# A change to a kernel

A Trainium2 kernel in raw Bass. Each change is traced through the code before it is run; then its result is given, and at the end why.

## The inputs

From the reference program:

~~~python
D_MODEL = 1024
BATCH = 1
SEQ = 256
DEPTH = 2
D_MIX = D_MODEL
D_FF = 2816
NSA_HEADS = 8
NSA_KV_GROUPS = 2
NSA_HEAD_DIM = 64
NSA_GROUP_SIZE = NSA_HEADS // NSA_KV_GROUPS
NSA_OUT = NSA_HEADS * NSA_HEAD_DIM
NSA_KV_DIM = NSA_KV_GROUPS * NSA_HEAD_DIM
CMP_BLOCK = 32
CMP_STRIDE = 16
SLC_BLOCK = 64
SLC_TOPK = 8
WINDOW = 512
Q_BLOCK = 128
POOL_WINDOWS = (2, 4, 8, 16)
POOL_GROUPS = 4
POOL_GROUP_DIM = 64
POOL_DIM = POOL_GROUPS * POOL_GROUP_DIM
GLA_HEADS = 4
GLA_KEY_DIM = 32
GLA_VAL_DIM = 64
GLA_GATE_RANK = 16
GLA_TAU = 16.0
GLA_CHUNK = 64
GLA_QK = GLA_HEADS * GLA_KEY_DIM
GLA_OUT = GLA_HEADS * GLA_VAL_DIM
IN_SPLITS = (NSA_OUT, NSA_KV_DIM, NSA_KV_DIM, NSA_KV_DIM, NSA_KV_DIM, NSA_KV_DIM, NSA_KV_DIM,
             3 * NSA_HEADS, POOL_DIM, GLA_QK, GLA_QK, GLA_OUT, GLA_GATE_RANK, GLA_OUT)
D_IN = NSA_OUT + 6 * NSA_KV_DIM + 3 * NSA_HEADS + POOL_DIM + 2 * GLA_QK + 2 * GLA_OUT + GLA_GATE_RANK
ALPHA = (2.0 * DEPTH) ** 0.25
LN_EPS = 1e-5
def setup_inputs(seed=0):
    out = dict(first_inputs(seed))
    for name, value in second_inputs(seed + 1).items():
        if name != "x":
            out[name + "_2"] = value
    return out
def setup_inputs(seed=0):
    import zlib
    import numpy as np
    out = dict(_drawn_inputs(seed))
    spreads = {}
    factors = {'cmp_pe': 3.684,
     'gla_ba': 3.363,
     'gla_norm_g': 3.501,
     'ada_b_2': 2.834,
     'ln_mix_b_2': 3.331,
     'ln_ffn_g_2': 8.388,
     'ln_ffn_b_2': 9.415,
     'mlstm_conv_b_2': 4.379,
     'mlstm_norm_w_2': 35.122,
     'mlstm_skip_2': 42.294,
     's5_lambda_re_2': 64.0,
     's5_lambda_im_2': 54.36,
     's5_b_re_2': 47.824,
     's5_b_im_2': 63.448,
     's5_c_re_2': 63.232,
     's5_c_im_2': 49.792,
     's5_log_dt_2': 40.752,
     's5_b_glu_2': 23.86,
     'ln_mix_g_2': 3.007}
    for name, (base, spread) in spreads.items():
        noise = np.random.default_rng([zlib.crc32(name.encode()), seed]).standard_normal(out[name].shape)
        drawn = base * np.exp(spread * noise) if base else spread * noise
        out[name] = __import__('jax').numpy.asarray(drawn.astype(out[name].dtype))
    for name, factor in factors.items():
        out[name] = (out[name] * factor).astype(out[name].dtype)
    return out
~~~

## The kernel

This version passes the check below. Parts that the changes do not touch are left out, as marked.

~~~python
from contextlib import ExitStack
import numpy as np
import concourse.bass as bass
from concourse import mybir
F32 = mybir.dt.float32
F32R = mybir.dt.float32r
U32 = mybir.dt.uint32
ALU = mybir.AluOpType
ACT = mybir.ActivationFunctionType
AX_X = mybir.AxisListType.X
P = 128
SEQ = 256
NT = SEQ // P
D = 1024
KD = D // P
DEPTH = 2
D_FF = 2816
CHUNK = 512
CHUNKS = [(c, min(CHUNK, D_FF - c)) for c in range(0, D_FF, CHUNK)]
NC = len(CHUNKS)
NG = NC * NT
FT = D_FF // P
ALPHA = (2.0 * DEPTH) ** 0.25
# ... lines 24 to 48 left out
def shape_constants():
# ... lines 50 to 53 left out
    parts["ident"] = (p == f)
    parts["ones"] = np.ones((P, P))
# ... lines 56 to 106 left out
    def after(self, name, rep=0):
# ... lines 108 to 110 left out
        self.slot, self.landed, self.over, self.before = slot, landed, over, before
class Ring:
# ... lines 113 to 123 left out
        before, self.over[slot] = self.over[slot], [over, over]
        return Panel(slot, self.landed[slot][0], over, [b for i, b in enumerate(before) if b is not None and b not in before[:i]])
    def take_place(self, place, over):
        slot, at = divmod(place, 2)
        self.landed[slot][at] += 16
        before, self.over[slot][at] = self.over[slot][at], over
# ... lines 130 to 132 left out
        self.place, self.landed, self.before = place, landed, before
TAIL = SLOTS
UP_HALVES = 4 * NC - 2
MOD_LATE = {UP_HALVES - 1: NC - 2, UP_HALVES + 1: NC - 1}
FFN_HALVES = UP_HALVES + FT // 2
# ... lines 138 to 140 left out
GATE_END = {(4 * c + 1 if c < NC - 1 else UP_HALVES - 2): c for c in range(NC)}
UP_END = {(4 * c + 3 if c < NC - 1 else UP_HALVES - 1): c for c in range(NC)}
# ... lines 143 to 146 left out
def build_program(nc, A, out, const_at, upto=None):
    stages = STAGES if upto is None else STAGES[:STAGES.index(upto) + 1]
    with ExitStack() as ctx:
        program(nc, A, out, const_at, stages, ctx)
def program(nc, A, out, const_at, stages, ctx):
    def sb(name, shape, dt=F32):
        return ctx.enter_context(nc.sbuf_tensor(name, shape, dt))
    def sem(name):
        return ctx.enter_context(nc.semaphore(name))
    psum = ctx.enter_context(nc.psum_tensor("psum", [P, 8, 512], F32))
    n_const = sum(n for _, n in const_at.values())
    consts = sb("consts", [P, n_const])
    def const(name):
        start, n = const_at[name]
        return consts[:, start:start + n]
    ident, ones = const("ident"), const("ones")
    x = sb("x", [P, NT, D])
    lnp = sb("lnp", [P, 3, D])
    bn = sb("bn", [P, NT, 2, 6])
    mv = sb("mv", [P, NT, 2])
    std = sb("std", [P, NT])
    rstd = sb("rstd", [P, NT])
    table_of = sb("table_of", [P, 1])
    eps = sb("eps", [P, 5])
    cols_a = sb("cols_a", [P, 120])
    cols_b = sb("cols_b", [P, 110])
    lam = sb("lam", [P, 96])
    pe_col = sb("pe_col", [P, DEPTH * 2, CMP_BLOCK])
    cond = sb("cond", [P, KD])
    w2bd = sb("w2bd", [P, DEPTH * 2, P])
    poolbd = sb("poolbd", [P, DEPTH * 2, P])
    gla_wa2 = sb("gla_wa2", [16, DEPTH, P])
    gla_norm = sb("gla_norm", [P, DEPTH, GLA_H * GLA_V])
# ... lines 180 to 186 stand in the diff
    token_of_slot = sb("token_of_slot", [P, 1], U32)
    x_dram = nc.dram_tensor("x_rows", [SEQ, D], F32, kind="Internal").ap()
    gate_dram = nc.dram_tensor("gate_rows", [4, D], F32, kind="Internal").ap()
    y_dram = nc.dram_tensor("y_rows", [(EXPERTS - 1) * P, D], F32, kind="Internal").ap()
    rows_clear = sb("rows_clear", [P, 1])
    row_of_token = sb("row_of_token", [P, 2, NT], U32)
    ARENA = 18480
    places = (("ring", [P, SLOTS, SLOT]), ("tail", [P, HALF]), ("xT", [P, KD, SEQ]), ("z", [P, NT, D]), ("arena", [P, ARENA]))
    with ExitStack() as named:
        ring, tail, xT, z, arena = (named.enter_context(nc.sbuf_tensor(n, shape, F32)) for n, shape in places)
    ring_r, tail_r, xT_r, z_r, arena_r = (sb(n + "_r", shape, F32R) for n, shape in places)
    class Carve:
        def __init__(self, start=0, end=ARENA, of=None):
            self.at, self.end, self.of = start, end, arena if of is None else of
        def take(self, *dims, parts=P):
            n = int(np.prod(dims))
            v = self.of[0:parts, self.at:self.at + n]
            self.at += n
            assert self.at <= self.end, (self.at, self.end)
            if len(dims) == 1:
                return v
            names = "abcd"[:len(dims)]
            return v.rearrange(f"p ({' '.join(names)}) -> p {' '.join(names)}", **dict(zip(names[1:], dims[1:])))
    cv = Carve()
    cols_a_nat = cv.take(P)
    cols_b_nat = cv.take(P)
    lam_nat = cv.take(P, parts=96)
    dt_nat = cv.take(2, parts=96)
    pe_nat = cv.take(DEPTH * 2, 2, HD, parts=CMP_BLOCK)
    ring_landed = [sem(f"ring_landed{i}") for i in range(SLOTS + 1)]
# ... lines 217 to 220 left out
    mix_params_landed, second_params_landed = sem("mix_params_landed"), sem("second_params_landed")
# ... lines 222 to 236 left out
    ada_ready, mod_done, mod_ready, gate_row_ready, gate_stored = (
        sem("ada_ready"), sem("mod_done"), sem("mod_ready"), sem("gate_row_ready"), sem("gate_stored"))
# ... lines 239 to 254 left out
    NPARAM, NMIX, NSECOND = [0], [0], [0]
# ... lines 256 to 289 left out
    def s5_pe_order():
        names = []
        for n in range(S5_UNITS + 1):
            k, odd = divmod(n, 2)
# ... lines 294 to 317 left out
    def s5_dve_order():
        names = ["angle0", "k_zero"]
        for n in range(S5_UNITS):
            k, odd = divmod(n, 2)
# ... lines 322 to 330 left out
    s5A = Events(sem("s5_act"), ["dt", "mag", "abs", "cos", "mag2"] + [f"bt{i}" for i in range(4)] + s5_act_order() +
                 ["ones", "bias", "up0", "up1", "up2", "gelu1", "xh1", "up3", "sig00", "sig01"] +
# ... lines 333 to 382 left out
    def landed_half(pn, e=None):
        slot, at = divmod(pn.place, 2)
        n = pn.landed if e is None else e * STRIDE["landed"][slot][at] + pn.landed
        return (ring_landed, half_landed)[at][slot], n
    def place(pn, of=None):
        slot, at = divmod(pn.place, 2)
# ... lines 389 to 394 left out
        for dst, src in pieces:
# ... lines 396 to 401 left out
    def rows(w):
        return w.rearrange("(k p) n -> p k n", p=P)
    cols_a_at = dict(conv_w=0, conv_b=64, norm_w=80, skip=96, s5_d=112)
    cols_b_at = dict(ada_b=0, c=96, pool_scale=104, gla_ba=108)
    def load_param(eng, sem_, count, dst, src):
        eng.dma_start(dst, src).then_inc(sem_, 16)
        count[0] += 16
    def start_sp(sp):
        sp.dma_start(ident, A["consts"][:, 0:P]).then_inc(consts_landed, 16)
        sp.dma_start(x[:, :, :], A["x"].rearrange("b (t p) d -> p (b t) d", p=P)).then_inc(x_landed, 16)
    def start_act(act):
        def load(dst, src):
            load_param(act, params_landed, NPARAM, dst, src)
        load(cols_b_nat[0:96, :], A["ada_b_2"].rearrange("l (r p) -> (l r) p", p=P))
        load(cols_b_nat[96:104, :], A["c_2"].rearrange("b (r p) -> (b r) p", p=P))
        load(cols_b_nat[104:108, :], A["pool_scale"].rearrange("l (r p) -> (l r) p", p=P))
        load(cols_b_nat[108:110, :], A["gla_ba"])
        load(cols_a_nat[0:64, :], A["mlstm_conv_w_2"].rearrange("l k (r p) -> (l k r) p", p=P))
        load(cols_a_nat[64:80, :], A["mlstm_conv_b_2"].rearrange("l (r p) -> (l r) p", p=P))
        load(cols_a_nat[80:96, :], A["mlstm_norm_w_2"].rearrange("l (r p) -> (l r) p", p=P))
        load(cols_a_nat[96:112, :], A["mlstm_skip_2"].rearrange("l (r p) -> (l r) p", p=P))
        load(cols_a_nat[112:120, :], A["s5_d_2"].rearrange("l (r p) -> (l r) p", p=P))
        load(lam_nat[0:32, :], A["s5_lambda_re_2"].rearrange("l (s g) p -> (l s) (g p)", g=2))
        load(lam_nat[32:64, :], A["s5_lambda_im_2"].rearrange("l (s g) p -> (l s) (g p)", g=2))
    def columns_sp(sp):
        def load(dst, src):
            load_param(sp, params_landed, NPARAM, dst, src)
        load(dt_nat[64:96, :], A["s5_log_dt_2"].rearrange("l (s g) -> (l s) g", g=2))
        for i in range(2):
            load(pe_nat[:, :, i, :], A["cmp_pe"].rearrange("l v j d -> j (l v) d"))
# ... lines 432 to 441 stand in the diff
            half = slice(i * HD, (i + 1) * HD)
            load(w2bd[half, :, half], A["cmp_w2"].rearrange("l v i o -> i (l v) o"))
            load(poolbd[half, :, half], A["pool_w"].rearrange("l (t h) i o -> h i (l t) o", h=2)[i])
        load(gla_wa2[:, :, :], A["gla_wa2"].rearrange("l r n -> r l n"))
        for l in range(DEPTH):
            load(gla_norm[:, l, :], A["gla_norm_g"][l].partition_broadcast(P))
    def second_params_sp(sp):
        def load(dst, src):
            load_param(sp, second_params_landed, NSECOND, dst, src)
        for i, name in enumerate(("mlstm_wq_2", "mlstm_wk_2", "mlstm_wv_2")):
            load(qkv_w[:, i, :, :], A[name][0].rearrange("(t n) i o -> (n i) t o", n=P // QKV_BLOCK))
        load(gate_w[:, :, :], rows(A["mlstm_w_gates_2"][0]))
        load(gate_b[:, :], A["mlstm_b_gates_2"][0].partition_broadcast(P))
        load(router[:, :, :], rows(A["moe_router_2"][0]))
    def columns_act(act):
        act.wait_ge(param_cols, 4)
        act.copy(cols_a[:, :], psum[:, 0, 0:120]).then_inc(param_ready, 1)
        act.copy(cols_b[:, :], psum[:, 1, 0:110]).then_inc(param_ready, 1)
        act.copy(lam[:, :], psum[:, 2, 0:96]).then_inc(param_ready, 1)
        act.copy(pe_col[:, :, :], psum[:, 3, 0:4 * CMP_BLOCK].rearrange("p (v j) -> p v j", v=4)).then_inc(param_ready, 1)
        act.wait_ge(param_ready, 4)
        act.activation(cond[:, :], cols_b[:, 96:104], ACT.Silu).then_inc(param_ready, 1)
    def start_pool(pool):
        pool.memset(w2bd[:, :, :], 0.0).then_inc(params_clear, 1)
        pool.memset(poolbd[:, :, :], 0.0).then_inc(params_clear, 1)
    def start_dve(dve):
        dve.memset(eps[:, 0:1], 4.0 * LN_EPS)
        dve.memset(eps[:, 1:2], LN_EPS)
        dve.memset(eps[:, 3:4], np.pi / 2)
        dve.memset(eps[:, 4:5], ROUND)
# ... lines 472 to 481 left out
    def columns_pe(pe):
        pe.wait_ge(params_landed, NPARAM[0])
        pe.wait_ge(param_rows, 2)
        pe.transpose(psum[:, 0, 0:120], cols_a_nat[0:120, :], ident[0:120, 0:120]).then_inc(param_cols, 1)
        pe.transpose(psum[:, 1, 0:110], cols_b_nat[0:110, :], ident[0:110, 0:110]).then_inc(param_cols, 1)
        pe.transpose(psum[:, 2, 0:96], lam_nat[:, :], ident[0:96, 0:96]).then_inc(param_cols, 1)
        for v in range(4):
            last = pe.transpose(psum[:, 3, v * CMP_BLOCK:(v + 1) * CMP_BLOCK],
                                pe_nat[:, v, :, :].rearrange("j a d -> j (a d)"), ident[0:CMP_BLOCK, 0:CMP_BLOCK])
        last.then_inc(param_cols, 1)
    def turn_x(pe, q, t):
        if q > 0:
            pe.wait_ge(x_ready, NT * (q - 1) + t + 1)
        for b in range(2):
            for k in range(4):
                last = pe.transpose(psum[:, 2 * t + b, k * P:(k + 1) * P],
                                    x[:, t, (4 * b + k) * P:(4 * b + k + 1) * P], ident)
# ... lines 499 to 506 left out
    def modulate(eng, q, i):
        l, w = divmod(q - 6, 2)
        t, b = divmod(i, 2)
        eng.wait_ge(x_turned, 4 * q + i + 1)
        for k in range(4):
            dst, src = xT[:, 4 * b + k, t * P:(t + 1) * P], psum[:, i, k * P:(k + 1) * P]
            scale, shift = (mod_col[:, l, 3 * w + v, 4 * b + k:4 * b + k + 1] for v in (1, 0))
            if eng is nc.scalar:
                last = eng.activation(dst, src, ACT.Identity, scale=scale, bias=shift)
# ... lines 516 to 518 left out
    def modulate_act(act, q, t):
        act.wait_ge(mod_ready, 24)
# ... lines 521 to 535 left out
        part = slice(t * P, (t + 1) * P)
        dve.wait_ge(xh_ready, NT * n + t + 1)
        dve.tensor_tensor(xT_r[:, :, part], xT[:, :, part], xh[:, t, :, :], ALU.subtract).then_inc(xl_ready, 2)
    def keep_busy(pe, at, times):
        for _ in range(times):
            pe.matmul(psum[:, at, :], ones, const("bands")[:, 0:512], start=True, stop=True)
    def wait_xT(pe, q):
        pe.wait_ge(xT_ready, 4 * q + 4)
    def ln_pool(pool, m):
# ... lines 545 to 553 left out
        pool.dma_start(lnp[:, 0, :], g.partition_broadcast(P)).then_inc(lnp_landed, 16)
        pool.dma_start(lnp[:, 1, :], b.partition_broadcast(P)).then_inc(lnp_landed, 16)
        if m >= 6:
            pool.wait_ge(gate_stored, 16 * 8)
            pool.dma_start(lnp[:, 2, :], gate_dram[m - 6].partition_broadcast(P)).then_inc(lnp_landed, 16)
    def lnp_count(m):
        return 16 * (2 * (m + 1) + max(0, m - 5))
    def ln_dve(dve, step, m, source, ready, between=None, measured=None, own=None):
# ... lines 562 to 565 left out
        def residual(t):
# ... lines 567 to 570 left out
            if m >= 6:
                dve.tensor_tensor(z[:, t, :], y, lnp[:, 2, :], ALU.mult).then_inc(*step.one())
# ... lines 573 to 583 left out
        def center(t):
            dve.scalar_tensor_tensor(z[:, t, :], z[:, t, :], mv[:, t, 0:1], lnp[:, 0, :], ALU.subtract,
                                     ALU.mult).then_inc(*step.one())
        def scale(t):
# ... lines 588 to 591 left out
            dve.scalar_tensor_tensor(x[:, t, :], z[:, t, :], rstd[:, t:t + 1], lnp[:, 1, :], ALU.mult,
# ... lines 593 to 604 left out
        if measured is not None:
            measured()
        dve.wait_ge(var_ready, NT * m + 2)
        center(1)
        scale(1)
    def ln_act(act, m, t):
        half = m in (0, 2, 3, 5)
        if m == 0 and t == 0:
            act.wait_ge(param_rows, 1)
        act.wait_ge(var_ready, NT * m + t + 1)
        act.activation(std[:, t:t + 1], mv[:, t, 1:2], ACT.Sqrt,
                       bias=eps[:, 0:1] if half else eps[:, 1:2]).then_inc(std_ready, 1)
    def acc(t, half=None):
        if half is None:
            return psum[:, 4 + 2 * t:6 + 2 * t, :].rearrange("p b n -> p (b n)")
        return psum[:, 4 + 2 * t + half, :]
    FFN_OF = {0: 0, 2: 1, 3: 2, 5: 3, 7: 4}
    cv = Carve(of=arena_r)
    hT = cv.take(FT, SEQ)
    hTl = cv.take(FT, SEQ)
    cv = Carve(cv.at)
    act_g = cv.take(2, CHUNK)
    h = cv.take(2, CHUNK)
    ada_acc = cv.take(CHUNK)
    ada_w = cv.take(2, KD, CHUNK // 2)
    ada_w_end = cv.at
    cv = Carve(ada_w_end - 2 * HALF)
    y_sum = cv.take(NT, D)
    y_end = cv.at
    late_gate = cv.take(NT, EXPERTS + 1)
# ... lines 635 to 641 stand in the diff
    hT_slots, hTl_slots = cv.take(FT, P), cv.take(FT, P)
    xg = cv.take(KD, P)
    xu = Carve(cv.at).take(KD, P)
    xgl = cv.take(KD, P)
    cv = Carve(cv.at)
    pick = cv.take(NT, P)
    spread = cv.take(NT, P)
    cv = Carve(cv.at, of=arena_r)
    scatter = cv.take(NT * P)
    y_part = cv.take(D)
    y_low = Carve(y_low_at, of=arena_r).take(D)
    y_rows = Carve(y_low_at).take(D)
    x_rows = Carve(y_low_at + D).take(D)
    y_scaled = x_rows
    class Pass:
        def __init__(self, key, tiles=NT, e=None):
            self.key, self.tiles, self.e = key, tiles, e
            self.n = key if isinstance(key, int) else None
            self.last = e == EXPERTS - 1 if isinstance(e, int) else False
            runs = key if e is None else e + 5
            self.halves = runs * FFN_HALVES
            self.first = key * NG if e is None else e * (NC * tiles) + 5 * NG
            self.hT, self.hTl = (hT, hTl) if tiles == NT else (hT_slots, hTl_slots)
        def next(self):
            return Pass(self.key, self.tiles, self.e + 1)
        def x_parts(self, k, t):
            if self.tiles == 1:
                return xg[:, k, :], xgl[:, k, :]
            return xh[:, t, k, :], xT_r[:, k, t * P:(t + 1) * P]
        def h_parts(self, f, t):
            return self.hT[:, f, t * P:(t + 1) * P], self.hTl[:, f, t * P:(t + 1) * P]
        def banks(self, c, t):
            b = 2 * self.tiles * ((c + 1) % 2) + 2 * t
            return psum[:, b, :], psum[:, b + 1, :]
        def groups(self, c):
            return self.first + self.tiles * (c + 1)
        def before(self, g, lag=2):
            v = self.first + (g - lag + 1)
            return v if not isinstance(v, int) or v > 0 else None
    def half_of(i):
        if i < UP_HALVES:
            c, j = divmod(i, 4)
            return ("g", c, j) if j < (2 if c < NC - 1 else 1) else ("u", c, j - (2 if c < NC - 1 else 1))
        return "d", 2 * (i - UP_HALVES), 0
    def ffn_sp(sp, key, wg, wu, wd, e=None):
        for i in range(FFN_HALVES):
            kind, c, j = half_of(i)
            if kind == "d":
                src = rows(wd)[:, c:c + 2, :]
            else:
                c0, w = CHUNKS[c]
                k = slice(j * KD // 2, (j + 1) * KD // 2) if c < NC - 1 else slice(0, KD)
                src = rows(wg if kind == "g" else wu)[:, k, c0:c0 + w]
            load_half(sp, PN[key, i], src, e)
            if (key, i) == (0, 3):
                columns_sp(sp)
            if (key, i) == (0, 5):
# ... lines 699 to 704 stand in the diff
            lhs, lhs_low = parts
            pe.matmul(dst, lhs_low, rhs, start=start, stop=False)
            pe.matmul(dst, lhs, rhs, start=False, stop=False)
            return pe.matmul(dst, lhs, rhs_low, start=False, stop=stop)
        def two(dst, parts, rhs, start):
            lhs, lhs_low = parts
            pe.matmul(dst, lhs_low, rhs, start=start, stop=False)
            return pe.matmul(dst, lhs, rhs, start=False, stop=False)
        def half_up(i):
            kind, c, j = half_of(i)
            low = place(PN[key, i], ring_r)
            w = CHUNKS[c][1]
            k0, nk = (4 * j, 4) if c < NC - 1 else (0, KD)
            is_gate = kind == "g"
            pe.wait_ge(upper_ready, r.halves + (i + 1))
            up_ = upper[i % UPPERS].rearrange("p (k n) -> p k n", n=w)
            low = low.rearrange("p (k n) -> p k n", n=w)
            if tiles == 1 and i < 2:
                dst = r.banks(c, 0)[0][:, 0:w]
                pe.wait_ge(xgh_ready, 2 * e + (i + 1))
                for k in range(nk):
                    pe.matmul(dst, r.x_parts(k0 + k, 0)[0], up_[:, k, :], start=k0 + k == 0, stop=False)
                pe.wait_ge(lower_ready, r.halves + (i + 1))
                for k in range(nk):
                    pe.matmul(dst, r.x_parts(k0 + k, 0)[0], low[:, k, :], start=False, stop=False)
                pe.wait_ge(xg_ready, 2 * e + (i + 1))
                for k in range(nk):
                    mm = pe.matmul(dst, r.x_parts(k0 + k, 0)[1], up_[:, k, :], start=False, stop=k0 + k == KD - 1)
                mm.then_inc(halves_used, 1)
                return
            for t in range(tiles):
                dst = r.banks(c, t)[0 if is_gate else 1][:, 0:w]
# ... lines 737 to 739 left out
            for t in range(tiles):
                dst = r.banks(c, t)[0 if is_gate else 1][:, 0:w]
# ... lines 742 to 744 left out
        def opening():
# ... lines 746 to 751 left out
            def products(i, t, x_part, w_parts, start=False, stop=False):
                dst = r.banks(0, t)[i // 2][:, 0:w]
# ... lines 754 to 819 left out
                pe.wait_ge(lower_ready, r.halves + (i + 1))
            else:
                pe.wait_ge(upper_ready, r.halves + (i + 1))
            up_ = upper[i % UPPERS].rearrange("p (f n) -> p f n", n=D)
            low = low.rearrange("p (f n) -> p f n", n=D)
            products = [(f, t, half) for f in (f0, f0 + 1) for t in range(tiles) for half in range(2)]
            if tiles == 1 and i == FFN_HALVES - 1:
                products.sort(key=lambda fth: fth[2])
            if tiles == NT and i == FFN_HALVES - 1:
                products.sort(key=lambda fth: fth[1])
            if not last_half:
                for f, t, half in products:
                    two(acc(t, half), r.h_parts(f, t), up_[:, f - f0, half * CHUNK:(half + 1) * CHUNK], f == 0)
                pe.wait_ge(lower_ready, r.halves + (i + 1))
                for f, t, half in products:
                    mm = pe.matmul(acc(t, half), r.h_parts(f, t)[0], low[:, f - f0, half * CHUNK:(half + 1) * CHUNK],
                                   start=False, stop=False)
                mm.then_inc(halves_used, 1)
                return
            for f, t, half in products:
                cols = slice(half * CHUNK, (half + 1) * CHUNK)
                mm = three(acc(t, half), r.h_parts(f, t), up_[:, f - f0, cols],
                           low[:, f - f0, cols], f == 0, f == FT - 1)
                if tiles == 1 and f == FT - 1 and half == 0:
                    mm.then_inc(half_done, 1)
            mm.then_inc(halves_used, 1)
        def turn(c):
            for t in range(tiles):
                g = tiles * c + t
                pe.wait_ge(h_ready, r.first + (g + 1))
                for f in range(CHUNKS[c][1] // P):
# ... lines 851 to 869 stand in the diff
                c = i // 4
                if tiles == NT and e is not None and c == 0:
                    pe.wait_ge(moe_added, e + 1)
                if c >= 2:
                    pe.wait_ge(hL_ready, r.groups(c - 2))
                    if has_mod:
                        pe.wait_ge(mod_ready, r.n * NC + c - 1)
# ... lines 877 to 884 stand in the diff
            elif r.n is not None and i >= FFN_HALVES - UPPERS:
                if i == FFN_HALVES - 1:
                    last_halves()
            else:
                (half_up if i < UP_HALVES else half_down)(i)
            if i in GATE_END and GATE_END[i] > 0 or i == UP_HALVES:
                c = GATE_END[i] - 1 if i in GATE_END else NC - 1
                turn(c)
                if has_mod and c < NC - 2:
                    mod(c)
            if has_mod and i in MOD_LATE:
                mod(MOD_LATE[i])
            if i == 3 and r.n == 0:
                columns_pe(pe)
                pe.wait_ge(param_ready, 4)
            if i == 4 * 2 + 3 and tiles == 1 and r.last:
                turn_spread(pe)
            if i == 4 * 3 + 1 and tiles == 1 and not r.last:
                index_pe(pe, e + 1)
            if i == UP_HALVES - 1 and tiles == 1:
                if not r.last:
                    turn_rows(pe, e + 1)
                pe.wait_ge(half_copied, 2 * e + 2)
        if has_mod:
            pe.wait_ge(mod_ready, (r.n + 1) * NC)
    def upper_act(act, r, i):
        act.wait_ge(*landed_half(PN[r.key, i], r.e))
        before = PN[r.key, "upper"][i // 2].before if r.e is None and i < UPPERS else []
        if before and before[0][0] is not halves_used:
            for b in before:
# ... lines 915 to 928 left out
    def ffn_act(act, r):
        tiles = r.tiles
        def silu(c):
            w = CHUNKS[c][1]
            for t in range(tiles):
# ... lines 934 to 939 left out
                act.activation(act_g[:, g % 2, 0:w], r.banks(c, t)[0][:, 0:w], ACT.Silu).then_inc(act_ready, 1)
        def copy_h(c):
            nf = CHUNKS[c][1] // P
            for t in range(tiles):
                act.wait_ge(h_turned, r.first + (tiles * c + t + 1))
                act.copy(r.hT[:, 4 * c:4 * c + nf, t * P:(t + 1) * P],
                         r.banks(c, t)[0][:, 0:nf * P].rearrange("p (f n) -> p f n", f=nf)).then_inc(hT_ready, 1)
        for i in range(FFN_HALVES):
# ... lines 948 to 960 left out
            if i == UP_HALVES + 1:
                copy_h(NC - 1)
# ... lines 963 to 968 left out
            if i in (UP_HALVES + 3, UP_HALVES + 4) and tiles == 1 and not r.last:
                gathered_act(act, r.e + 1, (i - UP_HALVES - 3,))
    def ffn_dve(dve, step, r):
        tiles = r.tiles
        def hidden(c):
# ... lines 974 to 976 left out
            for t in range(tiles):
                g = tiles * c + t
                v = r.before(g)
                if v is not None:
                    dve.wait_ge(h_turned, v)
                dve.wait_ge(act_ready, r.first + (g + 1))
                dve.tensor_tensor(h[:, g % 2, 0:w], act_g[:, g % 2, 0:w], r.banks(c, t)[1][:, 0:w], ALU.mult)\
                   .then_inc(h_ready, 1)
        def lower_h(c):
            nf = CHUNKS[c][1] // P
            for t in range(tiles):
                part = slice(4 * c, 4 * c + nf), slice(t * P, (t + 1) * P)
                dve.wait_ge(hT_ready, r.first + (tiles * c + t + 1))
                dve.tensor_tensor(r.hTl[:, part[0], part[1]],
                                  r.banks(c, t)[0][:, 0:nf * P].rearrange("p (f n) -> p f n", f=nf),
                                  r.hT[:, part[0], part[1]], ALU.subtract).then_inc(hL_ready, 1)
        has_mod = r.n is not None and r.n < 4
        for i in range(FFN_HALVES):
            if i == UP_HALVES - 1 and r.e is None:
                lower_h(NC - 2)
            if i + 2 < FFN_HALVES:
                if i > 0 or r.n is None:
                    lower_dve(dve, r, i + 2)
            elif r.e is not None and tiles == 1:
                if not r.last:
                    lower_dve(dve, r.next(), i + 2 - FFN_HALVES)
            elif r.e is not None:
                with dve.If(r.e < EXPERTS - 1):
                    lower_dve(dve, r.next(), i + 2 - FFN_HALVES)
            if i - 1 in GATE_END and GATE_END[i - 1] > 0 or i == UP_HALVES + 1:
                c = GATE_END[i - 1] - 1 if i - 1 in GATE_END else NC - 1
# ... lines 1008 to 1019 stand in the diff
                if has_mod:
                    ada(dve, step, r.n, UP_END[i], 0)
                    ada(dve, step, r.n, UP_END[i], 1)
            if r.n == 4 and "s5" in stages and UP_HALVES + 4 <= i < UP_HALVES + 8:
                s5_scale_b_dve(dve, step, i - UP_HALVES - 4)
            if i == 4 * 4 and tiles == 1 and not r.last:
                index_dve(dve, r.e + 1)
            if r.last and i == 6:
                named_dve(dve, step)
            if r.last and UP_HALVES + 2 <= i < UP_HALVES + 8:
                summed_dve(dve, i - UP_HALVES - 2)
            if i in (UP_HALVES + 2, UP_HALVES + 3) and tiles == 1 and not r.last:
                gathered_dve(dve, r.e + 1, (i - UP_HALVES - 2,))
            if i in (UP_HALVES + 5, UP_HALVES + 6) and tiles == 1 and not r.last:
                gathered_lower_dve(dve, r.e + 1, (i - UP_HALVES - 5,))
    def ada(dve, step, n, c, j):
        i = n * NC + c
        if i == 0 and j == 0:
            dve.wait_ge(param_ready, 5)
        if i > 0 and j == 0:
            dve.wait_ge(mod_done, i)
        dve.wait_ge(ada_landed[j], 16 * (i + 1))
        sums = ada_acc[:, j * (CHUNK // 2):(j + 1) * (CHUNK // 2)]
        for k in range(KD):
            src = ada_w[:, j, k, :]
            if k == 0:
                ins = dve.tensor_scalar(sums, src, cond[:, k:k + 1], None, ALU.mult)
            else:
                ins = dve.scalar_tensor_tensor(sums, src, cond[:, k:k + 1], sums, ALU.mult, ALU.add)
            if k < KD - 1:
                ins.then_inc(*step.one())
                dve.wait_ge(*step.now())
            else:
                ins.then_inc(ada_ready, 1)
    def mod_out(dve, n, c, sums):
        l, a = divmod(n * NC + c, 12)
# ... lines 1056 to 1069 stand in the diff
        for j in range(2):
            if i > 0:
                pool.wait_ge(ada_ready, 2 * i - 1 + j)
            c0 = a * CHUNK + j * (CHUNK // 2)
            pool.dma_start(ada_w[:, j, :, :], rows(A["ada_w_2"][l])[:, :, c0:c0 + CHUNK // 2]).then_inc(ada_landed[j], 16)
    def gate_pool(pool, n):
        for c in range(NC):
            i = n * NC + c
            if c == 0:
                load_ada(pool, i)
            if c < NC - 1:
                load_ada(pool, i + 1)
            l, a = divmod(i, 12)
            v, part = divmod(a, 2)
# ... lines 1084 to 1091 stand in the diff
    vv = cv.take(2, NT, P)
    gates = cv.take(NT, 3 * HEADS)
    zc = cv.take(2, 2, SEQ)
    g1 = cv.take(2, CMP_STRIDE)
    g1rep = cv.take(HEADS, CMP_STRIDE)
    kcT = cv.take(CMP_STRIDE)
    vblk = cv.take(REP, GROUPS, HD)
    u_sb = cv.take(NT, 256)
    out_at = cv.at
    gqk = cv.take(2, SEQ)
    gv = cv.take(NT, GLA_H * GLA_V)
    gaT = cv.take(SEQ)
    sr = cv.take(NT, GLA_H * GLA_V)
    gl_min, gl_abs, gl_b, gl_eb, gl_enb, gl_ekd = (cv.take(SEQ) for _ in range(6))
    gl_q, gl_k, gl_kd = (cv.take(SEQ) for _ in range(3))
    kdT = cv.take(NT, P)
    s_blk = cv.take(4, GLA_H * GLA_V)
    at_sb = cv.take(GLA_H, NT, P)
    sq = cv.take(NT, GLA_H * GLA_V)
    ss = cv.take(NT, GLA_H)
    ss_std = cv.take(NT, GLA_H)
    oC = cv.take(NT, GLA_H * GLA_V)
    pooledT = cv.take(2, SEQ)
    pT = cv.take(2, 2 * CHUNK)
    p_sb = cv.take(2, 2 * CHUNK)
    pc = cv.take(NT, HEADS, CMP_STRIDE)
    pc_max = cv.take(NT * HEADS)
    pc_sum = cv.take(NT * HEADS)
    pcT = cv.take(NT, P)
    nmax = cv.take(6, HEADS)
    rsum = cv.take(6, HEADS)
# ... lines 1123 to 1177 left out
    def mix_pe(pe, l, q):
# ... lines 1179 to 1207 left out
        def turn_p(i):
            t, b, r0, nr, nk, at = unit(i)
            pe.wait_ge(*mixV.after(f"p{i}", l))
            for g in range(GROUPS):
                for j in range(nr):
                    for kt in range(t + 1):
                        from_, to = g * CHUNK + j * nk + kt * P, kt * nr * P + j * P
                        mm = pe.transpose(bank(at + g)[:, to:to + P], p_sb[:, i % 2, from_:from_ + P], ident)
# ... lines 1216 to 1247 left out
        pe.wait_ge(mix_params_landed, NMIX[0])
# ... lines 1249 to 1266 left out
        for t in range(NT):
            mm = pe.transpose(bank(5)[:, t * P:(t + 1) * P], gl_kd[:, t * P:(t + 1) * P], ident)
# ... lines 1269 to 1280 left out
        for n, dst in enumerate((half(5, 1), half(4, 0), half(5, 0))):
# ... lines 1282 to 1314 left out
        for v in range(2):
            for j in range(CMP_BLOCK):
                late, pos = divmod(j, CMP_STRIDE)
# ... lines 1318 to 1371 left out
        for t in range(NT):
            mm = pe.transpose(bank(2)[:, t * P:(t + 1) * P], pc[:, t, :, :].rearrange("p h n -> p (h n)"), ident)
        mm.then_inc(*mixP.inc("pcT", l))
        pe.wait_ge(*mixA.after("pcT", l))
        for t in range(NT):
            for j in range(2):
                mm = pe.transpose(bank(2)[:, (2 * t + j) * P:(2 * t + j + 1) * P], oC[:, t, j * P:(j + 1) * P], ident)
# ... lines 1379 to 1392 left out
    def mix_act(act, step, l):
# ... lines 1394 to 1400 left out
        act.activation(gl_abs, gl_abs, ACT.Ln, bias=1.0).then_inc(*mixA.inc("ln1", l))
# ... lines 1402 to 1426 left out
        act.activation(ss_std[:, :, :], ss[:, :, :], ACT.Sqrt, bias=eps[:, 2:3], scale=1.0 / GLA_V)\
           .then_inc(*mixA.inc("ss_std", l))
        def exps(i):
            t, b, r0, nr, nk, at = unit(i)
            act.wait_ge(*mixV.after(f"m{i}", l))
            for g in range(GROUPS):
                for j in range(nr):
                    u = g * nr + j
                    ins = act.activation(p_sb[:, i % 2, u * nk:(u + 1) * nk], bank(at + g)[:, j * nk:(j + 1) * nk], ACT.Exp,
                                         bias=nmax[:, i, u:u + 1], accum_out=rsum[:, i, u:u + 1])
# ... lines 1437 to 1469 left out
        for i in range(2):
            ins = act.mul(xh[:, :, 4 + i, :], bank(0)[:, i * SEQ:(i + 1) * SEQ].rearrange("p (t n) -> p t n", t=NT), cols_b[:, 104 + 2 * l + i:105 + 2 * l + i])
# ... lines 1472 to 1484 left out
    def mix_dve(dve, step, l):
# ... lines 1486 to 1488 left out
        dve.wait_ge(mix_params_landed, NMIX[0])
# ... lines 1490 to 1492 left out
        dve.tensor_scalar(gl_min, bank(0)[:, SEQ:2 * SEQ], cols_b[:, 108 + l:109 + l], None, ALU.add)\
# ... lines 1494 to 1618 left out
        each = pc_sum.rearrange("p (t g r) -> p t g r", t=NT, g=GROUPS)
# ... lines 1620 to 1627 left out
        for i in range(2):
            ins = dve.scalar_tensor_tensor(xT_r[:, 4 + i, :].rearrange("p (t n) -> p t n", t=NT),
                                           bank(0)[:, i * SEQ:(i + 1) * SEQ].rearrange("p (t n) -> p t n", t=NT),
                                           cols_b[:, 104 + 2 * l + i:105 + 2 * l + i], xh[:, :, 4 + i, :], ALU.mult, ALU.subtract)
# ... lines 1632 to 1647 left out
    def mix_pool(pool, step, l):
        pool.memset(s_blk[:, :, :], 0.0)
        pool.memset(at_sb[:, :, :, :], 0.0)
        pool.wait_ge(mix_params_landed, NMIX[0])
        pool.tensor_copy(mask_r, const("causal"))
        pool.tensor_copy(ident_r, ident)
# ... lines 1654 to 1734 left out
    def mlstm_pe(pe):
# ... lines 1736 to 1770 left out
        for which, src in enumerate((xc, xm)[::-1]):
# ... lines 1772 to 1782 left out
        for j in range(8):
            t, c4 = divmod(j, 4)
# ... lines 1785 to 1802 left out
        pe.matmul(bank(7)[:, f0 + ML_HEADS:f0 + 2 * ML_HEADS], ones, logf[:, 0, :], start=True, stop=False)
# ... lines 1804 to 1807 left out
        for j in range(NP2):
# ... lines 1809 to 1812 left out
            if j == 5:
                pe.wait_ge(*mlV.after("diag"))
                for t, to in enumerate((4, 7)):
                    mm = pe.matmul(bank(to), ones, diag[:, t, :, :].rearrange("p h n -> p (h n)"), start=True, stop=True)
# ... lines 1817 to 1827 left out
        for t in range(NT):
# ... lines 1829 to 1831 left out
            for i in range(ML_HEADS * (t + 1)):
                mm = pe.transpose(ml_turned(t)[:, i * P:(i + 1) * P], sd[t][:, i * P:(i + 1) * P], ident)
# ... lines 1834 to 1844 left out
        def turn_h(t, i):
            pe.wait_ge(*(mlV.after(f"hn{t}") if i < 2 else mlV.after(f"hs{t}{i - 2}")))
            for c in range(4):
                ct = 4 * i + c
                mm = pe.transpose(bank(4 * t + i % 2)[:, c * P:(c + 1) * P], hn[:, t, ct * P:(ct + 1) * P], ident)
# ... lines 1850 to 1874 left out
    def mlstm_act(act, step):
# ... lines 1876 to 1882 left out
        for j in range(NP2):
# ... lines 1884 to 1888 left out
            for i in (2 * j, 2 * j + 1):
                ins = act.activation(xc[:, i, :], xc[:, i, :], ACT.Silu, bias=col_a("conv_b", i))
# ... lines 1891 to 1898 left out
        act.activation(logf[:, :, :], logf[:, :, :], ACT.Ln, bias=1.0).then_inc(*mlA.inc("ln1"))
        for j in range(NP2):
            act.copy(ml_q[:, 2 * j:2 * j + 2, :], out_of(j, f"q{j}", j)).then_inc(*mlA.inc(f"q{j}"))
        for t in range(NT):
            nk = P * (t + 1)
            act.wait_ge(*mlV.after(f"m{t}"))
            for hh in range(ML_HEADS):
                ins = act.activation(sd[t][:, hh * nk:(hh + 1) * nk], sd[t][:, hh * nk:(hh + 1) * nk], ACT.Exp,
                                     bias=ml_neg[:, t, hh:hh + 1])
# ... lines 1908 to 1916 left out
        def deviation(t):
            act.wait_ge(*mlV.after(f"mv{t}"))
            act.activation(ml_std[:, t, :], ml_v2[:, t, :], ACT.Sqrt, bias=eps[:, 1:2]).then_inc(*mlA.inc(f"hstd{t}"))
# ... lines 1920 to 1924 left out
    def mlstm_dve(dve, step):
# ... lines 1926 to 1981 left out
        def copy_v(j):
            t, c4 = divmod(j, 4)
# ... lines 1984 to 2002 left out
        for t in range(NT):
            ins = dve.tensor_tensor(diag[:, t, :, :], ident.unsqueeze(1).to_broadcast([P, ML_HEADS, P]),
# ... lines 2005 to 2030 left out
        def moments(n):
            t, hh = divmod(n, ML_HEADS)
# ... lines 2033 to 2095 left out
    b_wide, b_next = (row.rearrange("p (a s g h) -> p a s g h", a=2, s=S5_T, g=2) for row in (y_row, arena[:, y_end:y_end + HALF]))
# ... lines 2097 to 2105 left out
    def s5_load_b(pool):
        pool.wait_ge(halves_used, 4 * FFN_HALVES + UP_HALVES)
        for i, part in enumerate(("re", "im")):
            src = A[f"s5_b_{part}_2"][0].rearrange("(s g) p h -> (g p) s h", g=2)
            pool.dma_start(b_nat[:, i, :, :], src).then_inc(b_landed, 16)
    def s5_discrete_act(act):
# ... lines 2112 to 2118 left out
        act.activation(l_cos, l_cos, ACT.Sin, scale=-TURN, bias=eps[:, 3:4]).then_inc(*s5A.inc("cos"))
# ... lines 2120 to 2149 left out
    def s5_scale_b_dve(dve, step, piece):
# ... lines 2151 to 2154 left out
        later, part = divmod(piece, 2)
# ... lines 2156 to 2171 left out
    def s5_unit(n):
        k, u = divmod(n, 2)
# ... lines 2174 to 2180 left out
    def s5_sp(sp):
        sp.wait_ge(halves_used, 5 * FFN_HALVES)
        for i, part in enumerate(("re", "im")):
# ... lines 2184 to 2189 left out
        for i in range(4):
            h_, value = divmod(i, 2)
# ... lines 2192 to 2217 left out
    def s5_act(act, step):
        def angles(k):
            act.wait_ge(*s5A.after(f"rot{k - 1}" if k > 0 else "bt3"))
            for j in range(QUAD):
                turns = turn[:, QUAD * k + j:QUAD * k + j + 1]
                act.activation(phase[:, j, :], steps, ACT.Identity, scale=turns)
                ins = act.activation(whole[:, j, :], steps, ACT.Identity, scale=turns, bias=eps[:, 4:5])
            ins.then_inc(*s5A.inc(f"phase{k}"))
        def rotations(k):
# ... lines 2227 to 2234 left out
            act.activation(r[:, 0, :, :], r[:, 0, :, :], ACT.Sin, scale=-TURN, bias=eps[:, 3:4]).then_inc(*s5A.inc(f"rot{k}"))
# ... lines 2236 to 2252 left out
        def copy_b(i):
            act.wait_ge(*s5P.after(f"bt{i}"))
            half, which = divmod(i, 4)
# ... lines 2256 to 2281 left out
        act.copy(glu_ones, ones[0:1, :]).then_inc(*s5A.inc("ones"))
        act.wait_ge(bias_landed, 16)
        act.copy(bias_hi, z_row[0:1, :]).then_inc(*s5A.inc("bias"))
# ... lines 2285 to 2299 left out
        part = slice(k1 - KD // 2, k1)
# ... lines 2301 to 2320 left out
    def s5_dve(dve, step):
# ... lines 2322 to 2373 left out
        dve.wait_ge(*s5A.after("bias"))
# ... lines 2375 to 2382 left out
    def gated_dve(dve, step, h_, t):
# ... lines 2384 to 2389 left out
        link(dve.tensor_tensor(gate, gate, lnp[:, 2, cols], ALU.mult))
# ... lines 2391 to 2400 left out
    def turn_b(pe, i):
        half, which = divmod(i, 4)
        for k in range(4):
            s0 = QUAD * (4 * half + k)
            mm = pe.transpose(bank(turned_b(i))[:, k * P:(k + 1) * P],
                              (b_wide, b_next)[which // 2][:, which % 2, s0:s0 + QUAD, :, :].rearrange("p s g h -> p (s g h)"),
                              ident)
# ... lines 2408 to 2411 left out
    def s5_pe(pe):
# ... lines 2413 to 2434 left out
        def turn_c(k):
# ... lines 2436 to 2440 left out
            for i in range(2):
                mm = pe.transpose(bank(7)[:, i * P:(i + 1) * P], c_nat[:, i, k, :], ident)
# ... lines 2443 to 2453 left out
        def inputs(n):
            k, u = divmod(n, 2)
# ... lines 2456 to 2469 left out
        for n in range(S5_UNITS + 1):
            k, odd = divmod(n, 2)
# ... lines 2472 to 2490 left out
        def biased(p, t):
            h_, is_value = divmod(p, 2)
# ... lines 2493 to 2535 left out
    def route_pe(pe, q):
# ... lines 2537 to 2549 left out
        pe.matmul(bank(6)[:, EXPERTS:2 * EXPERTS], ones, r_sel[:, 0, :], start=True, stop=False)
        pe.matmul(bank(6)[:, EXPERTS:2 * EXPERTS], const("upto"), r_sel[:, 1, :], start=False, stop=True)
        for t in range(NT):
            mm = pe.matmul(bank(6)[:, 2 * EXPERTS:3 * EXPERTS], ones, r_sel[:, t, :], start=t == 0, stop=t == NT - 1)
# ... lines 2554 to 2638 left out
    def turn_rows(pe, e):
        pe.wait_ge(rows_landed, 16 * e)
        for k in range(KD):
            mm = pe.transpose(bank(6 + k // 4)[:, (k % 4) * P:(k % 4 + 1) * P], x_rows[:, k * P:(k + 1) * P], ident)
# ... lines 2643 to 2652 left out
    def gathered_dve(dve, e, parts=(0, 1), ready=None):
        dve.wait_ge(*((gathered, e + 1) if ready is None else ready))
        for part in parts:
            for k in range(4 * part, 4 * part + 4):
                ins = dve.tensor_scalar(xu[:, k, :], bank(6 + k // 4)[:, (k % 4) * P:(k % 4 + 1) * P],
                                        mod_col[:, 1, 4, k:k + 1], mod_col[:, 1, 3, k:k + 1], ALU.mult, ALU.add)
            ins.then_inc(xu_ready, 1)
    def gathered_act(act, e, parts=(0, 1)):
        for part in parts:
# ... lines 2662 to 2664 left out
        for part in parts:
# ... lines 2666 to 2668 left out
    def turn_spread(pe):
        pe.wait_ge(spread_ready, 1)
        pe.wait_ge(xg_ready, 2 * EXPERTS)
        for t in range(NT):
            mm = pe.transpose(bank(6)[:, t * P:(t + 1) * P], spread[:, t, :], ident)
# ... lines 2674 to 2685 left out
        for i, dst in enumerate((z, y_sum)):
# ... lines 2687 to 2693 left out
    def summed_dve(dve, piece):
        t, which = divmod(piece, 3)
# ... lines 2696 to 2698 left out
        elif which == 1:
            dve.wait_ge(sums_ready, 3 * t + 1)
            ins = dve.tensor_tensor(z[:, t, :], z[:, t, :], lnp[:, 2, :], ALU.mult)
# ... lines 2702 to 2742 left out
    def last_dve(dve, step):
# ... lines 2744 to 2756 left out
        def center(t):
            dve.wait_ge(var_ready, NT * 9 + t + 1)
            dve.scalar_tensor_tensor(z[:, t, :], z[:, t, :], mv[:, t, 0:1], lnp[:, 0, :], ALU.subtract, ALU.mult)\
               .then_inc(*step.one())
        def scale(t):
            dve.wait_ge(std_ready, NT * 9 + t + 1)
            link(dve.reciprocal(rstd[:, t:t + 1], std[:, t:t + 1]))
            dve.scalar_tensor_tensor(x[:, t, :], z[:, t, :], rstd[:, t:t + 1], lnp[:, 1, :], ALU.mult, ALU.add)\
               .then_inc(x_ready, 1)
        for half in range(2):
            cols = slice(half * 512, (half + 1) * 512)
            dve.wait_ge(*((half_done, EXPERTS) if half == 0 else (halves_used, (5 + EXPERTS) * FFN_HALVES)))
            dve.tensor_tensor(y_scaled[:, cols], acc(0, half), lnp[:, 2, cols], ALU.mult).then_inc(last_scaled, 1)
# ... lines 2770 to 3045 left out
INPUTS = ["x", "ln_g", "ln_b", "ffn_wg", "ffn_wu", "ffn_wd", "w_in", "w_out", "cmp_pe", "cmp_w1", "cmp_w2", "pool_w",
          "pool_scale", "gla_wa2", "gla_ba", "gla_norm_g", "c_2", "ada_w_2", "ada_b_2", "ln_mix_g_2", "ln_mix_b_2",
# ... lines 3048 to 3055 left out
    A = {name[3:]: nc.dram_tensor(name, a.shape, mybir.dt.from_np(a.dtype), kind="ExternalInput").ap()
         for name, a in arrays.items()}
# ... lines 3058 to 3067 left out
~~~

## The check

Each version is built for the chip and then run in the instruction-level simulator with its race detector on. The run must end, and the outputs must be finite and agree with the reference within bounds. A version can fail by a data race, a semaphore race, a deadlock, NaN or inf, wrong values, a read of memory that it has not written, or a refusal by the build. The simulator fills memory that was never written with NaN and refuses most reads of bytes that still belong to an earlier tile.

## Change 1, to the kernel above

~~~diff
--- before.py
+++ after.py
@@ -180,7 +180,7 @@
     qkv_w = sb("qkv_w", [P, 3, ML_T, QKV_BLOCK])
     gate_w = sb("gate_w", [P, 3 * ML_T, 2 * ML_HEADS])
     gate_b = sb("gate_b", [P, 2 * ML_HEADS])
-    ada_gb = sb("ada_gb", [8, CHUNK])
+    gate_col = sb("gate_col", [P, 8, 4])
     over = sb("over", [1, 1], mybir.dt.int32)
     router = sb("router", [P, KD, EXPERTS])
     mod_col = sb("mod_col", [P, DEPTH, 6, KD])
@@ -432,10 +432,6 @@
     def mix_params_sp(sp):
         def load(dst, src):
             load_param(sp, mix_params_landed, NMIX, dst, src)
-        ada_b = A["ada_b_2"].rearrange("l (v r n) -> l v r n", v=6, n=CHUNK)
-        for l in range(DEPTH):
-            for w in range(2):
-                load(ada_gb[4 * l + 2 * w:4 * l + 2 * w + 2, :], ada_b[l, 2 + 3 * w])
         load(consts[:, P:], A["consts"][:, P:])
         sp.wait_ge(params_clear, 2)
         for i in range(2):
@@ -635,7 +631,6 @@
     expert_gate = late_gate[:, :, 1:]
     route = cv.take(NT, 128)
     y_low_at = cv.at
-    gate_row = lnp[0:1, 2, :].rearrange("p (a n) -> p a n", a=2)
     xh = z_r[:, :, :].rearrange("p t (k n) -> p t k n", k=KD)
     upper = [ring_r[:, 3, 0:HALF], ring_r[:, 3, HALF:], tail_r[:, :]]
     cv = Carve(of=arena_r)
@@ -699,6 +694,10 @@
                 mix_params_sp(sp)
             if (key, i) == (1, 5):
                 second_params_sp(sp)
+    def mod_sums(r, c):
+        if c == NC - 2:
+            return r.banks(NC - 1, 1)[1][:, CHUNK - 4:CHUNK]
+        return r.banks(c, 0)[1][:, 0:4]
     def ffn_pe(pe, r):
         key, e, tiles = r.key, r.e, r.tiles
         def three(dst, parts, rhs, rhs_low, start, stop):
@@ -851,19 +850,11 @@
                     mm = pe.transpose(r.banks(c, t)[0][:, f * P:(f + 1) * P], h[:, g % 2, f * P:(f + 1) * P], ident)
                 mm.then_inc(h_turned, 1)
         def mod(c):
-            l, a = divmod(r.n * NC + c, 12)
-            v, part = divmod(a, 2)
-            dst = r.banks(c, 0)[1]
+            dst = mod_sums(r, c)
             pe.wait_ge(ada_ready, 2 * (r.n * NC + c + 1))
-            pe.wait_ge(mix_params_landed, NMIX[0])
-            if v in (2, 5):
-                row = 4 * l + 2 * (v // 3) + part
-                pe.matmul(dst[0:1, :], ones[:, 0:1], ada_acc[:, :], start=True, stop=False)
-                pe.matmul(dst[0:1, :], ident[0:8, row:row + 1], ada_gb[:, :], start=False, stop=True).then_inc(mod_done, 1)
-            else:
-                for f in range(4):
-                    mm = pe.matmul(dst[:, f:f + 1], ada_acc[:, f * P:(f + 1) * P], ones[:, 0:1], start=True, stop=True)
-                mm.then_inc(mod_done, 1)
+            for f in range(4):
+                mm = pe.matmul(dst[:, f:f + 1], ada_acc[:, f * P:(f + 1) * P], ones[:, 0:1], start=True, stop=True)
+            mm.then_inc(mod_done, 1)
         has_mod = r.n is not None and r.n < 4
         for i in range(FFN_HALVES):
             if i < UP_HALVES and i % 4 == 0:
@@ -877,8 +868,6 @@
             if i >= UP_HALVES:
                 c = (i - UP_HALVES) // 2
                 pe.wait_ge(hL_ready, r.groups(max(c, NC - 2)) if tiles == NT and c < NC - 1 else r.groups(c))
-                if i == UP_HALVES and has_mod:
-                    pe.wait_ge(mod_ready, r.n * NC + NC - 1)
             if r.n is not None and i < 3:
                 if i == 0:
                     opening()
@@ -1008,12 +997,12 @@
                 if i != UP_HALVES - 1 or r.e is not None:
                     lower_h(c)
                 if has_mod and c < NC - 2:
-                    mod_out(dve, r.n, c, r.banks(c, 0)[1])
+                    mod_out(dve, r.n, c, mod_sums(r, c))
             if has_mod and i - 1 in MOD_LATE and MOD_LATE[i - 1] == NC - 1:
-                mod_out(dve, r.n, NC - 1, r.banks(NC - 1, 0)[1])
+                mod_out(dve, r.n, NC - 1, mod_sums(r, NC - 1))
             if i in UP_END:
                 if has_mod and i in MOD_LATE:
-                    mod_out(dve, r.n, MOD_LATE[i], r.banks(MOD_LATE[i], 0)[1])
+                    mod_out(dve, r.n, MOD_LATE[i], mod_sums(r, MOD_LATE[i]))
                 hidden(UP_END[i])
                 if i == 3 and r.n == 0:
                     columns_dve(dve)
@@ -1056,14 +1045,12 @@
         v, part = divmod(a, 2)
         i = n * NC + c
         dve.wait_ge(mod_done, i + 1)
+        bias = cols_b[:, l * 48 + a * 4:l * 48 + a * 4 + 4]
         if v in (2, 5):
             j = 2 * (2 * l + v // 3) + part
-            if j >= 2:
-                dve.wait_ge(gate_stored, 16 * (j - 1))
-            dve.tensor_scalar(gate_row[0:1, j % 2, :], sums[0:1, :], 1.0, None, ALU.add).then_inc(mod_ready, 1)
+            dve.scalar_tensor_tensor(gate_col[:, j, :], sums, 1.0, bias, ALU.add, ALU.add).then_inc(mod_ready, 1)
         else:
-            bias = cols_b[:, l * 48 + a * 4:l * 48 + a * 4 + 4]
-            dve.scalar_tensor_tensor(mod_col[:, l, v, part * 4:part * 4 + 4], sums[:, 0:4],
+            dve.scalar_tensor_tensor(mod_col[:, l, v, part * 4:part * 4 + 4], sums,
                                      1.0 if v in (1, 4) else 0.0, bias, ALU.add, ALU.add).then_inc(mod_ready, 1)
     def load_ada(pool, i):
         l, a = divmod(i, 12)
@@ -1084,8 +1071,8 @@
             if v in (2, 5):
                 j = 2 * (2 * l + v // 3) + part
                 pool.wait_ge(mod_ready, i + 1)
-                pool.dma_start(gate_dram[j // 2:j // 2 + 1, part * CHUNK:(part + 1) * CHUNK],
-                               gate_row[0:1, j % 2, :]).then_inc(gate_stored, 16)
+                pool.dma_start(gate_dram[j // 2, part * CHUNK:(part + 1) * CHUNK].rearrange("(f p) -> p f", p=P),
+                               gate_col[:, j, :]).then_inc(gate_stored, 16)
     cv = Carve()
     qT = cv.take(REP, SEQ)
     kT = cv.take(2, SEQ)
~~~

### Trace

1. The hunks, in the diff's order.
 - Declarations: `ada_gb` [8, 512] goes and `gate_col` [P, 8, 4] comes. SBUF per partition falls from 2048 to 128 bytes for this name.
 - `mix_params_sp`: four loads into `ada_gb` go, so NMIX falls by 64. `consts[:, P:]` stays.
 - The alias `gate_row` (in `lnp[0:1, 2, :]`) goes.
 - New `mod_sums(r, c)`: bank and columns for the ada column sums.
 - `mod(c)` on PE: row form removed, `pe.wait_ge(mix_params_landed, NMIX[0])` removed, four column matmuls always.
 - The PE wait on `mod_ready` at `i == UP_HALVES` goes.
 - `ffn_dve`: `mod_out` takes `mod_sums`.
 - `mod_out`: gates go to `gate_col[:, j, :]`, and the `gate_stored` wait goes.
 - `gate_pool`: the store to `gate_dram` comes from [128, 4] columns.

2. Constants. D_FF = 2816 gives chunks of 512 five times and 256 once, so NC = 6, UP_HALVES = 22, FFN_HALVES = 33 and MOD_LATE = {21: 4, 23: 5}. GATE_END is 1, 5, 9, 13, 17, 20. UP_END is 3, 7, 11, 15, 19, 21. With two tiles, `banks(c, t)` begins at 4 for even c and at 0 for odd c, plus 2t. `acc` covers banks 4 to 7.

3. Does the new place for chunk 4 collide? `mod_sums(r, 4)` is `r.banks(5, 1)[1][:, 508:512]`, which is bank 3. Chunk 5 is 256 wide, so its up product uses columns 0:256 of that bank. PE emits `mod(4)` at i = 21, after `half_up(21)`. Its `start=True` clears written-bits of the bank but not data, as the Trainium skill's PSUM page states. No printed matmul adds to chunk 5's up sums afterwards. On DVE at i = 21, `mod_out(..., mod_sums(r, 4))` precedes `hidden(5)` and begins with `dve.wait_ge(mod_done, i + 1)`, so neither DVE read of bank 3 meets the write. ACT's silu of chunk 5 reads banks 0 and 2. This closes.

4. Is the removed `mod_ready` wait at i = 22 still needed? It kept the down products off bank 5 while DVE read old chunk 4 sums there. The sums now lie in bank 3, and `half_down(22)` writes banks 4 to 7. Chunk 4's own readers of banks 4 to 7 are covered: `pe.wait_ge(hL_ready, r.groups(max(c, NC - 2)) ...)` covers copy and lowering, and `turn(4)` waits for `h_ready`. `turn(5)` then writes banks 0 and 2 only. Closed.

5. Chunk 5 and the early chunks. `mod(5)` at i = 23 writes bank 1, columns 0:4. `turn(5)` at i = 22 has already waited for `h_ready` of both tiles, so `hidden(5)` has left bank 1. `mod(0)` at i = 5 writes bank 5 after `turn(0)` waited for `h_ready`. Chunk 2 reuses bank 5 from i = 10, after i = 8 waited for `mod_ready` n*6 + 1. For c = 5 at i = 20 the value is n*6 + 4, so `mod_out(3)` has left bank 1. The pass ends with `pe.wait_ge(mod_ready, (r.n + 1) * NC)`. Closed.

6. Does the deletion of the `gate_stored` wait open a reuse? j = 2*(2l + v//3) + part runs 0 to 7, and each `gate_col[:, j, :]` is written once. No slot is reused. The pool store waits `mod_ready, i + 1`, and eight stores of 16 meet `pool.wait_ge(gate_stored, 16 * 8)`. Closed.

7. Values of the gate. Chunk a holds rows a*512 + f*128 + p. Column f of `sums` is partition p of that row. The bias is `cols_b[:, l*48 + a*4 : +4]`, the transpose of `ada_b_2` rows in 128s, 48 per layer, so it matches. The result is (sum + 1) + bias, equal to the former 1 + (sum + bias). DVE has waited for `param_ready` 5 in its first `ada`. The destination rearranged `(f p) -> p f` is [128, 4] against a [128, 4] source. Its last dimension is strided in DRAM, which the Trainium skill's DMA page treats as one descriptor per element, slow but legal. 512 elements are few. The vector instruction has one PSUM tensor input and one SBUF input. Values and operands hold.

8. What else did `pe.wait_ge(mix_params_landed, NMIX[0])` cover? The name `ada_gb` is gone, but the matmul still reads `ones[:, 0:1]`. Who writes `ones`? `ident, ones = const("ident"), const("ones")` are both slices of `consts`. `start_sp` does `sp.dma_start(ident, A["consts"][:, 0:P]).then_inc(consts_landed, 16)`, so `ident` occupies columns 0:128 and `ones` lies at column 128 or later. The printed writer of those columns is `load(consts[:, P:], A["consts"][:, P:])` in `mix_params_sp`, counted on `mix_params_landed`.

9. Does another wait on PE cover it? For pass 0: `mix_params_sp` is issued by SP at (key, i) = (0, 5), after the DMA for half 5. PE reaches `mod(0)` at its own i = 5. The printed waits before it are `columns_pe` on `params_landed` and `param_rows`, `param_ready` 4, the half waits `upper_ready` and `lower_ready`, `h_ready` in `turn(0)`, and `ada_ready` 2. `params_landed` counts other loads. `ada_ready` descends from `ada_landed`, `param_ready` and DVE steps. Half 5's landing belongs to a DMA issued before the constants' DMA. None descends from `mix_params_landed`.

10. Could a later half on the same SP queue order it? `mod(0)` follows half 5, and none of the printed waits before it is on a later half's landing. The next printed PE wait on it is in `mix_pe`, after pass 0. Left-out lines of `opening` could hold one, but none printed does.

11. Consequence. In pass 0, `pe.matmul(dst[:, f:f + 1], ada_acc[...], ones[:, 0:1], ...)` reads SBUF bytes that a DMA writes with nothing between them. SP can run ahead through the ring, and `mod(0)` also needs the ada weights and DVE work, so the bytes have probably arrived by then. NaN or a read of unwritten memory is therefore less likely than the detector's report of an unordered pair.

12. Weighing. The bank 3 move, the dropped `mod_ready` wait and the gate columns all close. What remains is the dropped wait on `mix_params_landed`, which also guarded `ones`. The expected first failure is a data race between the load of `consts[:, P:]` and PE's `mod(0)` in pass 0. Unwritten memory is the lesser alternative should the DMA be late.

Verdict before the run: it fails with a data race (chance of passing: 9 in 100).

### Result

The version was refused by the build.

~~~text
ValueError: Your last dimension for gate_rows ap.ap=[[1, 128], [128, 4]] isn't contiguous! This results in O(n) DMAs for 1 element each. Fix or silence with `dma_start(..., allow_slow_non_contiguous=True)` or `with nc.allow_non_contiguous_dma(reason=...)`, which add [1, 1] padding
  line 150, in build_program: program(nc, A, out, const_at, stages, ctx)
  line 2815, in program: @block.gpsimd
  line 2823, in _: gate_pool(pool, int(st[3:]))
  line 1074, in gate_pool: pool.dma_start(gate_dram[j // 2, part * CHUNK:(part + 1) * CHUNK].rearrange("(f p) -> p f", p=P),
~~~

## Trying a fix

The build refuses the store in `gate_pool`. The access pattern [[1, 128], [128, 4]] belongs to the `gate_rows` side: `"(f p) -> p f"` makes f the last dimension with step 128, so each element is its own run. The change set this off with `gate_col` holding row element f*128 + p in partition p; step 7 called it slow but legal. A repair without silencing the check needs runs in DRAM. If gate sums take element p*4 + f instead, the store is [[4, 128], [1, 4]] and the row keeps its order for the `lnp` load. The matmul's stationary columns must then step by 4, and the bias must follow: `cols_b` has the other order. Separately, step 8's dropped wait on `mix_params_landed` leaves `ones` unguarded and must return; it also covers the new bias load.

~~~diff
--- before.py
+++ after.py
@@ -182,4 +182,5 @@
     gate_b = sb("gate_b", [P, 2 * ML_HEADS])
     gate_col = sb("gate_col", [P, 8, 4])
+    ada_gb = sb("ada_gb", [P, 8, 4])
     over = sb("over", [1, 1], mybir.dt.int32)
     router = sb("router", [P, KD, EXPERTS])
@@ -433,4 +434,9 @@
         def load(dst, src):
             load_param(sp, mix_params_landed, NMIX, dst, src)
+        ada_b = A["ada_b_2"].rearrange("l (v r p f) -> l v p r f", v=6, r=2, p=P)
+        for l in range(DEPTH):
+            for w in range(2):
+                j = 2 * (2 * l + w)
+                load(ada_gb[:, j:j + 2, :], ada_b[l, 2 + 3 * w])
         load(consts[:, P:], A["consts"][:, P:])
         sp.wait_ge(params_clear, 2)
@@ -853,6 +859,11 @@
             dst = mod_sums(r, c)
             pe.wait_ge(ada_ready, 2 * (r.n * NC + c + 1))
+            pe.wait_ge(mix_params_landed, NMIX[0])
+            if (r.n * NC + c) % 12 // 2 in (2, 5):
+                turned = ada_acc.rearrange("p (n f) -> p f n", f=4)
+            else:
+                turned = ada_acc.rearrange("p (f n) -> p f n", f=4)
             for f in range(4):
-                mm = pe.matmul(dst[:, f:f + 1], ada_acc[:, f * P:(f + 1) * P], ones[:, 0:1], start=True, stop=True)
+                mm = pe.matmul(dst[:, f:f + 1], turned[:, f, :], ones[:, 0:1], start=True, stop=True)
             mm.then_inc(mod_done, 1)
         has_mod = r.n is not None and r.n < 4
@@ -1049,5 +1060,5 @@
         if v in (2, 5):
             j = 2 * (2 * l + v // 3) + part
-            dve.scalar_tensor_tensor(gate_col[:, j, :], sums, 1.0, bias, ALU.add, ALU.add).then_inc(mod_ready, 1)
+            dve.scalar_tensor_tensor(gate_col[:, j, :], sums, 1.0, ada_gb[:, j, :], ALU.add, ALU.add).then_inc(mod_ready, 1)
         else:
             dve.scalar_tensor_tensor(mod_col[:, l, v, part * 4:part * 4 + 4], sums,
@@ -1072,5 +1083,5 @@
                 j = 2 * (2 * l + v // 3) + part
                 pool.wait_ge(mod_ready, i + 1)
-                pool.dma_start(gate_dram[j // 2, part * CHUNK:(part + 1) * CHUNK].rearrange("(f p) -> p f", p=P),
+                pool.dma_start(gate_dram[j // 2, part * CHUNK:(part + 1) * CHUNK].rearrange("(p f) -> p f", p=P),
                                gate_col[:, j, :]).then_inc(gate_stored, 16)
     cv = Carve()
~~~

The store now has runs of four floats, as the loads of `qkv_w` have, and sums, bias and row order agree at p*4 + f. NMIX regains 64, the count the passing kernel used. PE waits for it before every `mod`, and `mod_done` carries that order to the DVE read of `ada_gb`. Space is 256 bytes against the former 2048. The risks are the stationary operand's step of 4, the rearranged bias load, and a hidden fault in the bank 3 move. Chance of passing: 82 in 100.

The patched version passed the check.

The run confirms that the store with `"(p f) -> p f"` builds and that the outputs agree with the reference, though the patched version was not run on a chip. It cures the fault. The four bias loads and the wait in `mod` return; the gate columns stay. No run tested that wait alone. The forecast's "runs of four floats, as the loads of `qkv_w` have" rests on a left-out line: `QKV_BLOCK` has no printed value.

## Why change 1 failed

The rule comes from the builder's message: in a raw Bass kernel like this one, a `dma_start` whose last dimension is not contiguous is refused unless the call or its context permits it. Before the change the store took one row of 512 adjacent floats from `gate_row[0:1, j % 2, :]`, so it never met the rule. The Trainium skill's DMA page gives the cost behind it, one descriptor per element, and advises a rearrangement that makes the last dimension contiguous.

On a chip. The build refuses this version, so no program exists and nothing reaches a chip.

The trace in hindsight. Step 7 went wrong. It reached the right place, formed the [128, 4] destination, noted that "Its last dimension is strided in DRAM", and then called it "slow but legal". The skill page cited there speaks of cost and descriptors, and legality was assumed from that. The step pairs could be written down from the `rearrange` alone.

Steps 8 to 11 name what is, on the printed lines, a second fault: the removed wait also guarded `ones[:, 0:1]`, which lies in `consts[:, P:]`. Left-out lines on PE, those of `opening` among them, could hold another wait on `mix_params_landed`, so the fix's "leaves `ones` unguarded" is not settled by the printed code. The patched version puts that wait back before the matmuls. No run shows whether the race detector would report the pair without the wait. Step 12 repeated the error of step 7 when it counted the gate columns among the parts that "all close", and it ranked this race first, though a refusal at build comes before any simulated access.

To carry over. When a change alters the DRAM side of a DMA, load or store, by a `rearrange` or by a slice, write out the [step, count] pairs of the DRAM side: in raw Bass a last dimension that is not contiguous, such as one with step 128, is refused by the builder unless it is explicitly permitted, even where the values and shapes agree. Choosing which elements each partition holds can make that step 1, provided that every operand, the bias included, follows the same order.
